# A change to a kernel

A Trainium2 kernel in raw Bass. Each change is traced through the code before it is run; then its result is given, and at the end why.

## The inputs

From the reference program:

~~~python
D_MODEL = 1024
BATCH = 1
SEQ = 1024
DEPTH = 1
EPS = 1e-6
MEM_LEN = 256
SSM_WIDTH = D_MODEL // 2
SSM_GROUP = 16
SSM_GROUPS = SSM_WIDTH // SSM_GROUP
SSM_STATE = 64
SGU_WIDTH = D_MODEL // 2
SGU_HEADS = 4
SGU_HEAD_DIM = SGU_WIDTH // SGU_HEADS
CHUNK = 128
XA_HEADS = 4
XA_HEAD_DIM = 128
XA_WIDTH = XA_HEADS * XA_HEAD_DIM
N_BRANCHES = 3
BRANCH_WIDTH = 512
IN_COLS = SSM_WIDTH + 2 * SGU_WIDTH + XA_WIDTH
N_GROUPS = 8
EXPERTS_PER_GROUP = 8
N_EXPERTS = N_GROUPS * EXPERTS_PER_GROUP
TOP_K = 2
D_FF_EXPERT = D_MODEL // 2
MOE_BLOCK = 128
kernel_name = "hybrid_s5_gmlp_memxattn_hmoe"
~~~

The reference program's inputs, by name, type and shape:

~~~text
x: float32 [1, 1024, 1024]
mem: float32 [1, 256, 1024]
g_mix: float32 [1, 1024]
g_mem: float32 [1, 1024]
w_in: float32 [1, 1024, 2048]
w_gate: float32 [1, 1024, 3072]
b_gate: float32 [1, 3072]
lam_re: float32 [1, 32, 64]
lam_im: float32 [1, 32, 64]
log_dt: float32 [1, 32]
b_re: float32 [1, 32, 64, 16]
b_im: float32 [1, 32, 64, 16]
c_re: float32 [1, 32, 16, 64]
c_im: float32 [1, 32, 16, 64]
d_skip: float32 [1, 512]
w_glu: float32 [1, 512, 1024]
b_glu: float32 [1, 1024]
g_sgu: float32 [1, 512]
w_spatial: float32 [1, 4, 128, 128]
b_spatial: float32 [1, 4, 128]
w_kv: float32 [1, 1024, 1024]
w_branch: float32 [1, 3, 512, 1024]
w_out: float32 [1, 1024, 1024]
g_ffn: float32 [1, 1024]
w_group: float32 [1, 1024, 8]
b_group: float32 [1, 8]
w_router: float32 [1, 1024, 64]
b_router: float32 [1, 64]
w1: float32 [1, 64, 1024, 512]
w3: float32 [1, 64, 1024, 512]
w2: float32 [1, 64, 512, 1024]
g_final: float32 [1024]
~~~

## The kernel

This version passes the check below. Parts that the changes do not touch are left out, as marked.

~~~python
from contextlib import ExitStack
import math
# ... lines 3 to 8 stand in the diff
ACT = mybir.ActivationFunctionType
AX = mybir.AxisListType
P = 128
D = 1024
KD = D // P
T = 1024
NT = T // P
HALF = 512
MEM = 256
NM = MEM // P
W = 512
KW = W // P
HEADS = 4
G = 32
GH = 16
NP_ = 64
PAIRS = G // 2
STEP = 8
CH = T // STEP
QUADS = 4
QP = PAIRS // QUADS
NG, PER = 8, 8
E = NG * PER
FF = 512
CAP = 64
SLOTS = 3
TURNS = -(-E // SLOTS)
UNITS = E + 2 * T // CAP
SLOT_UNITS = TURNS + 2 * T // CAP
ROUTES = E + NG
# ... lines 39 to 46 left out
def bc(ap, axis, n):
    x = ap.unsqueeze(axis)
    shape = list(x.shape)
    shape[axis] = n
    return x.broadcast_to(shape)
class Steps:
    def __init__(self, eng, sem):
        self.eng, self.sem, self.base, self.n = eng, sem, 0, 0
# ... lines 55 to 58 left out
    def enter(self, i, per):
        self.kept = self.base + self.n
        self.base, self.n = self.kept + i * per, 0
    def leave(self, turns, per):
        assert self.n == per, (self.n, per)
        self.base, self.n = self.kept + turns * per, 0
def program(nc, x, mem, g_mix, g_mem, w_in, w_gate, b_gate, lam_re, lam_im, log_dt, b_re, b_im,
# ... lines 66 to 68 left out
    with ctx:
        def sb(name, shape, dt=F32):
            return ctx.enter_context(nc.sbuf_tensor(name, shape, dt))
        def sem(name):
# ... lines 73 to 83 stand in the diff
        spatialT = sb("spatialT", [P, HEADS, P])
        ident = sb("ident", [P, P])
        gate_bias = sb("gate_bias", [P, 3, KD])
        gate_bias_now = sb("gate_bias_now", [P, 2, 3])
        glu_bias = sb("glu_bias", [P, 2 * KW])
        sgu_gain = sb("sgu_gain", [P, KW])
        route_bias = sb("route_bias", [P, ROUTES])
        table_mark = sb("table_mark", [P, 2])
# ... lines 92 to 105 left out
        nT = norm_store[:, :].rearrange("p (k t) -> p k t", k=KD)
# ... lines 107 to 112 left out
        YC = mid_store[:, 4096:8192].rearrange("c (s g j h) -> c g j s h", s=STEP, j=PAIRS, g=2)
        CO = [unit[n][:, 0:PAIRS * 9 * GH].rearrange("p (j t h) -> p j t h", j=PAIRS, t=9) for n in (4, 9)]
        bc_store = unit[4][:, 2304:2304 + 6 * 256].rearrange("p (n j h) -> p n j h", n=6, j=PAIRS)
        B_in = [bc_store[:, n] for n in (0, 1)]
        B_bar = [bc_store[:, n] for n in (2, 3)]
        C_t = [bc_store[:, n] for n in (4, 5)]
        lam_v = unit[9][:, 2304:2304 + 60 * PAIRS].rearrange("p (n j) -> p n j", n=60)
        power = [unit[9][:, 3264 + 144 * r:3264 + 144 * (r + 1)].rearrange("p (j t) -> p j t", j=PAIRS)
                 for r in range(2)]
        c_raw = unit[9][:, 3552:3552 + 512].rearrange("q (n p) -> q n p", n=4)
        BinT = unit[5][:, :].rearrange("p (j r q) -> p j r q", j=PAIRS, r=2)
# ... lines 124 to 131 stand in the diff
        rot_tmp = [unit[10][:, 2048 + 512 * n:2048 + 512 * (n + 1)].rearrange("p (j c) -> p j c", j=QP)
                   for n in range(4)]
        state = [gain_b[:, 512 * r:512 * (r + 1)].rearrange("p (j c) -> p j c", j=QP) for r in range(2)]
        ysT = unit[10][:, :].rearrange("p (k t) -> p k t", k=KW)
        ysT_phase = unit[10][:, :].rearrange("p (k c s) -> p k s c", k=KW, s=STEP)
        def tiles(n, k):
            return unit[n][:, :].rearrange("p (k n) -> p k n", k=k)
# ... lines 139 to 145 stand in the diff
        v_rows = mid_store[:, 4096:8192].rearrange("p (i c) -> p i c", i=NT)
        qT, uT = tiles(9, KW), tiles(9, KW)
# ... lines 148 to 160 stand in the diff
        hot = [unit[10][:, 512 * n:512 * (n + 1)].rearrange("p (i e) -> p i e", i=NT) for n in range(2)]
# ... lines 162 to 164 left out
        before = unit[10][:, 2560:2560 + (NT + 1) * E].rearrange("p (i e) -> p i e", i=NT + 1)
# ... lines 166 to 169 left out
        exp_out = unit[9][:, 3264:3336]
# ... lines 171 to 186 stand in the diff
        hid = gain_a[:, 768:1024]
        hidT = rows_norm[1][:, 0:256].rearrange("p (j t) -> p j t", j=2)
        y_rows = [rows_norm[1][:, 512:1024], lane_row[:, :], spatialT[:, :, :].rearrange("p h t -> p (h t)")]
# ... lines 190 to 196 left out
        act_filled, act_drained = sem("act_filled"), sem("act_drained")
        dve_filled, dve_drained = sem("dve_filled"), sem("dve_drained")
# ... lines 199 to 203 left out
        row_normed = [sem(f"row_normed{s}") for s in range(2)]
        row_turned = [sem(f"row_turned{s}") for s in range(2)]
        gains_loaded, ssm_loaded, bias_loaded = sem("gains_loaded"), sem("ssm_loaded"), sem("bias_loaded")
        gain_loaded = {n: sem(f"gain_{n}_loaded") for n in ("mem", "ffn", "final", "spatial")}
# ... lines 208 to 215 stand in the diff
        skip_made, state_made, y_gelued = sem("skip_made"), sem("state_made"), sem("y_gelued")
        max_made, probs_made = sem("max_made"), sem("probs_made")
        v_normed, v_root, branch_b = sem("v_normed"), sem("v_root"), sem("branch_b")
        gate_bias_picked = sem("gate_bias_picked")
        merged, xf_made, xf_stored = sem("merged"), sem("xf_made"), [sem(f"xf_stored{s}") for s in range(2)]
# ... lines 221 to 231 left out
        act_jobs, dve_jobs = {}, {}
        def plan(jobs, name, n):
            jobs[name] = sum(c for _, c in jobs.values()), n
        for family, rows in (
            (act_jobs, (("x", NT), ("ssm_proj", STEP), ("bin", 8), ("chunk_in", 8), ("ysT", STEP),
                        ("glu_b", 8), ("mem", NM), ("k", HEADS), ("vm", NM), ("scores", 2 * NT),
                        ("v", NT), ("u", 2 * KW), ("gates", 6 * KD), ("xfT", 2 * NT))),
            (dve_jobs, (("x", NT), ("c", 1), ("kernel", 8), ("chunks", 4 * QUADS),
                        ("glu_a", 8), ("mem", NM), ("q", 2 * KW), ("attend", 3 * NT), ("wT", 1),
# ... lines 241 to 244 left out
        def job(jobs, name, i=0):
            return jobs[name][0] + i
        def jobs_end(jobs, name):
            return jobs[name][0] + jobs[name][1]
        def out_job(i):
            return job(dve_jobs, "out", 3 * i - 1 if i else 0)
# ... lines 251 to 272 left out
        def _(sp):
            x_tiles = x[0].rearrange("(i p) d -> i p d", p=P)
            for i in range(NT):
                sp.dma_start(x_rows[:, i], x_tiles[i]).then_inc(x_row_loaded[i], 16)
# ... lines 277 to 282 stand in the diff
                n = (STEP - s) * GH
                sp.dma_start(toep[s * GH:(s + 1) * GH, :, s * GH:P], KT[:, :, 0:n]).then_inc(toep_made, 16)
            sp.wait_ge(act_filled, jobs_end(act_jobs, "ssm_proj"))
            sp.dma_start(w_glu_s, w_glu[0].rearrange("(k p) n -> p k n", p=P)).then_inc(w_loaded["glu"], 16)
# ... lines 287 to 290 left out
            sp.dma_start(w_q, columns(w_in[0], 3 * W, W)).then_inc(w_loaded["q"], 16)
            mem_tiles = mem[0].rearrange("(i p) d -> i p d", p=P)
            for i in range(NM):
                sp.wait_ge(row_normed[i], NT // 2)
# ... lines 295 to 332 stand in the diff
                            sp.dma_start(w13[s][z][:, k, :, n, :], src[:, k]).then_inc(up_loaded[s], 16)
            def expert_down(w_down, s):
                sp.dma_start(w2s[s], w_down.rearrange("e (k p) n -> p (e k) n", p=P)).then_inc(down_loaded[s], 16)
            def expert(at):
                return (w1[0][at], w3[0][at]), w2[0][at]
# ... lines 338 to 346 left out
            up, down = expert(bass.ds(0, 1))
            expert_up(up, 0)
            expert_down(down, 0)
            for i in range(2, NT):
                sp.wait_ge(dve_drained, out_job(i - 2) + 2)
                sp.dma_start(rows_in[i % 2][:, :], x_tiles[i]).then_inc(x_loaded[i % 2], 16)
            sp.wait_ge(dve_filled, out_job(NT - 1) + 2)
# ... lines 354 to 362 stand in the diff
                up, down = expert(bass.ds(e, 1))
                sp.wait_ge(per_slot["gu_ready"][s], first)
                expert_up(up, s)
# ... lines 366 to 379 left out
        def _(pool):
# ... lines 381 to 389 left out
            for z in range(2):
                rows = (E + z * (UNITS - E) // 2) * CAP
                for n in range(2):
                    a = rows + n * 4 * P
                    pool.dma_start(y_dram[a:a + 4 * P].rearrange("(p b) d -> p (b d)", p=P), unit[6][:, :]
                                   ).then_inc(results_cleared, 16)
# ... lines 396 to 408 stand in the diff
                           ).then_inc(gain_loaded["spatial"], 16)
            pool.wait_ge(dve_filled, jobs_end(dve_jobs, "chunks"))
            pool.dma_start(gain_b[:, :], bc(g_mem[0], 0, P)).then_inc(gain_loaded["mem"], 16)
            for s in range(2):
                pool.wait_ge(row_normed[s], NT // 2 + 1)
# ... lines 414 to 428 stand in the diff
                                    pattern=[[1, P]], channel_multiplier=-1).then_inc(masks_made, 1)
# ... lines 430 to 470 left out
        def _(pe):
# ... lines 472 to 475 left out
            def dve_bank_for(n):
                if n >= 4:
                    pe.wait_ge(dve_drained, n - 3)
                return dve_bank[n % 4]
            def accumulate(out_, pairs, first=True):
                for n, (stationary, moving) in enumerate(pairs):
# ... lines 482 to 487 stand in the diff
                return ins
            pe.wait_ge(consts_made, 3)
            for i in range(NT):
                pe.wait_ge(row_normed[i % 2], i // 2 + 1)
# ... lines 492 to 506 left out
            for q in range(QUADS):
                for g2 in range(2):
                    bank = dve_bank_for(job(dve_jobs, "kernel", 2 * q + g2))
                    lanes = slice(64 * g2, 64 * g2 + 64)
                    for j in range(QP):
                        for r in range(2):
# ... lines 513 to 519 stand in the diff
                     ).then_inc(act_filled, 1)
            pe.wait_ge(act_drained, jobs_end(act_jobs, "bin"))
# ... lines 522 to 602 left out
            for i in range(NT):
# ... lines 604 to 612 left out
                for h in range(HEADS):
                    for m in range(NM):
                        ins = nc.tensor.matmul(bank[:, h * P:(h + 1) * P], vm[:, m, h * P:(h + 1) * P],
                                               probsT[i % 2][:, 2 * h + m], start=m == 0, stop=m == 1)
                ins.then_inc(dve_filled, 1)
# ... lines 618 to 634 stand in the diff
            for i in range(NT):
                bank = dve_bank_for(job(dve_jobs, "mixing", i))
                for h in range(HEADS):
                    ins = nc.tensor.matmul(bank[:, h * P:(h + 1) * P], v_rows[:, i, h * P:(h + 1) * P],
                                           spatialT[:, h], start=True, stop=True)
# ... lines 640 to 670 stand in the diff
                pe.wait_ge(xf_made, i + 1)
# ... lines 672 to 720 left out
# ... lines 721 to 752 stand in the diff
            def mean_root(src, dump, s, width=D):
# ... lines 754 to 837 left out
            nc.scalar.activation(root[:, :], meansq[:, :], ACT.Sqrt, bias=consts[:, 0:1]).then_inc(v_root, 1)
            for n in range(2 * KW):
                m, z = n // 2, n % 2
# ... lines 841 to 854 stand in the diff
                act.wait_ge(dve_drained, out_job(i) + 2)
# ... lines 856 to 892 left out
        def _(dve):
# ... lines 894 to 919 left out
            def L(n, m=1):
                return lam_v[:, n] if m == 1 else lam_v[:, n:n + m]
# ... lines 922 to 959 left out
# ... lines 960 to 965 stand in the diff
# ... lines 966 to 978 left out
            def complex_mul(o, a, b, tmp, conj_a=False):
                tt(tmp[0], a[0], b[0], ALU.mult)
                tt(tmp[1], a[1], b[1], ALU.mult)
                tt(tmp[2], a[0], b[1], ALU.mult)
                tt(tmp[3], a[1], b[0], ALU.mult)
                tt(o[0], tmp[0], tmp[1], ALU.add if conj_a else ALU.subtract)
                tt(o[1], tmp[2], tmp[3], ALU.subtract if conj_a else ALU.add)
# ... lines 986 to 991 left out
            tmp3 = [lane_tmp(n, (P, PAIRS, GH)) for n in range(4)]
# ... lines 993 to 995 left out
            for r in range(2):
                step(v.tensor_copy(power[r][:, :, 1:2], L(40 + r).unsqueeze(2)))
            for have in (1, 2, 4):
                tmp = [lane_tmp(n, (P, PAIRS, have)) for n in range(4)]
# ... lines 1000 to 1005 stand in the diff
            v.tensor_copy(C_t[1], cbank[:, 1]).then_inc(dve_drained, 1)
            dve.wait_ge(dve_drained, job(dve_jobs, "c") + 1)
            for n in range(3):
                pw = [bc(power[r][:, :, 3 * n:3 * n + 3], 3, GH) for r in range(2)]
                ct = [bc(C_t[r], 2, 3) for r in range(2)]
                tmp = [prep_tmp[:, 1024 * k:1024 * k + 768].rearrange("p (j t h) -> p j t h", j=PAIRS, t=3)
# ... lines 1012 to 1017 left out
                tt(o[0], tmp[0], tmp[1], ALU.subtract)
                step(v.scalar_tensor_tensor(out=o[1].rearrange("p j t h -> p j (t h)"),
# ... lines 1020 to 1052 stand in the diff
                tt(rot_tmp[2], ph[0], banks[1], ALU.mult)
                v.tensor_tensor(rot_tmp[3], ph[1], banks[0], ALU.mult).then_inc(dve_drained, 2)
                dve.wait_ge(dve_drained, n + 2)
# ... lines 1056 to 1118 left out
            for i in range(NT):
# ... lines 1120 to 1128 left out
                drain("attend", 3 * i + 2, lambda bank: v.tensor_copy(
# ... lines 1130 to 1135 stand in the diff
            dve.wait_ge(gain_loaded["spatial"], 16)
            dve.wait_ge(act_drained, jobs_end(act_jobs, "u"))
            for i in range(NT):
                k = job(dve_jobs, "mixing", i)
                dve.wait_ge(dve_filled, k + 1)
                t_ = parts[0].rearrange("p (h t) -> p h t", h=HEADS)
# ... lines 1142 to 1146 left out
                v.tensor_tensor(u_, u_, t_, ALU.mult).then_inc(branch_b, 1)
# ... lines 1148 to 1167 stand in the diff
                s = i % 2
                dve.wait_ge(x_loaded[s], 16 * (2 + i // 2))
                for z in range(2):
                    n = out_job(i) + z
                    dve.wait_ge(dve_filled, n + 1)
                    cols = slice(z * HALF, (z + 1) * HALF)
# ... lines 1174 to 1307 left out
~~~

## The check

Each version is built for the chip and then run in the instruction-level simulator with its race detector on. The run must end, and the outputs must be finite and agree with the reference within bounds. A version can fail by a data race, a semaphore race, a deadlock, NaN or inf, wrong values, a read of memory that it has not written, or a refusal by the build. The simulator fills memory that was never written with NaN and refuses most reads of bytes that still belong to an earlier tile. The race detector takes semaphore waits and drains, with what follows from them, as order. Queue order serves between TensorE's matmuls and transposes, except in the row-tile case below; on another engine it does not order a compute instruction's write after an earlier compute instruction's read, whatever the distance. It also counts as data races, when nothing orders them, two engines on one PSUM bank and 32-partition quadrant, reads included; two matmuls from different row tiles of one tiling mode into one bank and quadrant; and two Pool instructions in which different Q7 cores both read or both write the same 16 partitions, the cores being counted from each operand's start partition. A wait on an engine's compute instruction covers its earlier compute instructions. Most reads of SBUF or PSUM bytes last written under another tensor's name are refused, padding included.

## Change 1, to the kernel above

~~~diff
--- before.py
+++ after.py
@@ -3,6 +3,7 @@
 import concourse.bass as bass
 from concourse import mybir
 F32 = mybir.dt.float32
+F32R = mybir.dt.float32r
 I32 = mybir.dt.int32
 U32 = mybir.dt.uint32
 ALU = mybir.AluOpType
@@ -73,11 +74,18 @@
             return ctx.enter_context(nc.semaphore(name))
         act_bank = [ctx.enter_context(nc.psum_tensor(f"act_bank{i}", [P, 512], F32)) for i in range(4)]
         dve_bank = [ctx.enter_context(nc.psum_tensor(f"dve_bank{i}", [P, 512], F32)) for i in range(4)]
-        norm_store = sb("norm_store", [P, KD * T])
-        mid_store = sb("mid_store", [P, 8192])
-        unit = {n: sb(f"unit{n}", [P, 4096]) for n in range(4, 11)}
-        rows_in = [sb(f"rows_in{s}", [P, D]) for s in range(2)]
-        rows_norm = [sb(f"rows_norm{s}", [P, D]) for s in range(2)]
+        rounded = {}
+        def store(name, columns):
+            at = -(-nc.sbuf_base // 32) * 32
+            whole = sb(name, [P, columns])
+            rounded[name] = nc.alloc_sbuf_tensor_at(f"{name}_rounded", [P, columns], F32R, offset=at)
+            return whole
+        norm_store = store("norm_store", KD * T)
+        mid_store = store("mid_store", 8192)
+        unit = {n: store(f"unit{n}", 4096) for n in range(4, 11)}
+        rows_store = sb("rows_store", [P, 4 * D])
+        rows_in = [rows_store[:, D * s:D * (s + 1)] for s in range(2)]
+        rows_norm = [rows_store[:, D * s:D * (s + 1)] for s in (2, 3)]
         gain_a = sb("gain_a", [P, D])
         gain_b = sb("gain_b", [P, D])
         lane_row = sb("lane_row", [P, W])
@@ -124,8 +132,9 @@
         toep = unit[6][:, :].rearrange("p (g q) -> p g q", g=G)
         Lmat = [unit[8][:, 2048 * r:2048 * (r + 1)].rearrange("p (j t h) -> p j t h", j=PAIRS, t=STEP)
                 for r in range(2)]
-        phase = [unit[8][:, 2048 * r:2048 * (r + 1)].rearrange("p (j c) -> p j c", j=PAIRS)
+        phase = [rows_store[:, 2048 * r:2048 * (r + 1)].rearrange("p (j c) -> p j c", j=PAIRS)
                  for r in range(2)]
+        phase_tmp = [b[:, HALF * n:HALF * (n + 1)] for b in (gain_a, gain_b) for n in range(2)]
         KT = unit[10][0:GH, :].rearrange("h (g t) -> h g t", g=G)
         prep_tmp = unit[10][:, :]
         UT = [unit[10][:, 1024 * s:1024 * (s + 1)].rearrange("p (g c) -> p g c", g=2 * QP) for s in range(2)]
@@ -139,7 +148,14 @@
         yT = [tiles(6, KW), tiles(9, KW), tiles(10, KW)]
         w_ssm, w_glu_s = tiles(7, KD), tiles(7, KW)
         w_k, w_vm, w_q = tiles(4, KD), tiles(5, KD), tiles(8, KD)
-        w_v, w_u = tiles(7, KD), tiles(4, KD)
+        def pair(plain, name, a, n, k):
+            return [t_[:, a:a + n].rearrange("p (k n) -> p k n", k=k) for t_ in (plain, rounded[name])]
+        nT_r = rounded["norm_store"][:, :].rearrange("p (k t) -> p k t", k=KD)
+        nT_rest, nT_rest_r = zip(*(pair(unit[n], f"unit{n}", 0, 4096, 4) for n in (8, 5)))
+        w_v, w_v_r = pair(unit[7], "unit7", 0, 4096, KD)
+        w_v_high, w_v_high_r = pair(unit[4], "unit4", 0, 4096, KD)
+        w_u, w_u_r = pair(mid_store, "mid_store", 0, 4096, KD)
+        w_u_high, w_u_high_r = pair(unit[7], "unit7", 0, 4096, KD)
         memT = mid_store[:, 0:2048].rearrange("p (k m) -> p k m", k=KD)
         kT = mid_store[:, 2048:3072].rearrange("p (h m) -> p h m", h=HEADS)
         vm = mid_store[:, 3072:4096].rearrange("p (m c) -> p m c", m=NM)
@@ -148,13 +164,13 @@
         probs = [rows_norm[s][:, :].rearrange("p (h m) -> p h m", h=HEADS) for s in range(2)]
         probsT = [rows_in[s][:, :].rearrange("p (b t) -> p b t", b=8) for s in range(2)]
         glu_gate = [rows_norm[s][:, 0:HALF] for s in range(2)]
-        w_gate_s = [unit[n][:, 0:3072].rearrange("p (k i c) -> p k i c", k=KD, i=3) for n in (8, 5)]
-        w_br_s = [unit[7][:, 1536 * s:1536 * (s + 1)].rearrange("p (i k c) -> p i k c", i=3, k=KW)
-                  for s in range(2)]
+        w_gate_s, w_gate_r = zip(*(pair(unit[4], "unit4", 2048 * s, 1024, KD) for s in range(2)))
+        w_gate_high, w_gate_high_r = zip(*(pair(unit[4], "unit4", 2048 * s + 1024, 1024, KD) for s in range(2)))
+        w_br_s = [unit[7][:, 512 * s:512 * (s + 1)].rearrange("p (k c) -> p k c", k=KW) for s in range(2)]
         gates = [b[:, HALF * n:HALF * (n + 1)] for b in rows_norm for n in range(2)]
         parts = [b[:, HALF * n:HALF * (n + 1)] for b in rows_in for n in range(2)]
         mergedT = mid_store[:, :].rearrange("p (k t) -> p k t", k=KD)
-        w_out_s = [unit[n][:, :].rearrange("p (k n) -> p k n", k=4) for n in (4, 8)]
+        w_out_s = [unit[n][:, :].rearrange("p (k n) -> p k n", k=4) for n in (8, 5)]
         xfT = [unit[9][:, 1024 * s:1024 * (s + 1)].rearrange("p (k t) -> p k t", k=KD) for s in range(2)]
         w_route = unit[9][:, 2048:2048 + KD * ROUTES].rearrange("p (k r) -> p k r", k=KD)
         logits = unit[9][:, 2688:2688 + NT * ROUTES].rearrange("p (i r) -> p i r", i=NT)
@@ -171,16 +187,15 @@
         cap_steps = small[:, 464:479]
         exp_in = small[:, 546:618]
         spatial_raw = mid_store[:, 0:512].rearrange("t (h s) -> t h s", h=HEADS)
-        prep_phase_tmp = unit[10][:, 2048:4096]
         square_x = [b[:, :] for b in rows_norm]
         square_dump = rows_norm[0][:, 0:HALF]
         cmp_store = unit[9][:, 0:2048]
         def up(ap):
             return ap.rearrange("p (k h w n) -> p k h w n", k=4, h=2, w=2)
-        w13 = [[up(unit[5][:, :]), up(unit[6][:, :])],
+        w13 = [[up(unit[4][:, :]), up(unit[6][:, :])],
                [up(mid_store[:, 0:4096]), up(mid_store[:, 4096:8192])],
                [up(unit[8][:, :]), up(unit[9][:, :])]]
-        w2s = [tiles(n, 4) for n in (7, 4, 10)]
+        w2s = [tiles(n, 4) for n in (7, 5, 10)]
         xg = [rows_in[0], rows_in[1], rows_norm[0]]
         xT = gain_a[:, 0:512].rearrange("p (k t) -> p k t", k=KD)
         silu_g = gain_a[:, 512:768]
@@ -208,8 +223,13 @@
         spatial_loaded, spatial_masked = sem("spatial_loaded"), sem("spatial_masked")
         idx_copied = [sem(f"idx_copied{s}") for s in range(SLOTS)]
         w_loaded = {n: sem(f"w_{n}_loaded") for n in
-                    ("ssm", "glu", "k", "vm", "q", "v", "u", "out_lo", "out_hi", "route")}
-        gate_loaded = [sem(f"gate_loaded{s}") for s in range(2)]
+                    ("ssm", "glu", "k", "vm", "q", "v", "u", "out0", "out1", "out2", "out3", "route")}
+        nT_copied = [sem(f"nT_copied{k}") for k in range(KD)]
+        nT_split, v_split, u_high_made, u_split = (sem(n) for n in ("nT_split", "v_split", "u_high_made", "u_split"))
+        gate_loaded, gate_split, branch_loaded = ([sem(f"{n}{s}") for s in range(2)] for n in
+                                                  ("gate_loaded", "gate_split", "branch_loaded"))
+        powers_made, states_in_made = sem("powers_made"), sem("states_in_made")
+        phase_seeded, phases_made = sem("phase_seeded"), sem("phases_made")
         sin_args, sin_made, tables_made, toep_made = (
             sem("sin_args"), sem("sin_made"), sem("tables_made"), sem("toep_made"))
         toep_cleared, results_cleared = sem("toep_cleared"), sem("results_cleared")
@@ -277,6 +297,32 @@
             def columns(w, a, n):
                 return w[:, a:a + n].rearrange("(k p) n -> p k n", p=P)
             sp.dma_start(w_ssm, columns(w_in[0], 0, W)).then_inc(w_loaded["ssm"], 16)
+            for n, v in enumerate((lam_re, lam_im)):
+                for g2 in range(2):
+                    sp.dma_start(lam_v[64 * g2:64 * g2 + 64, n], v[0].rearrange("(g j) p -> g p j", g=2)[g2],
+                                  allow_slow_non_contiguous=True).then_inc(ssm_loaded, 16)
+            for g2 in range(2):
+                sp.dma_start(lam_v[64 * g2:64 * g2 + 64, 2], bc(log_dt[0].rearrange("(g j) -> g j", g=2)[g2], 0, 64),
+                              allow_slow_non_contiguous=True).then_inc(ssm_loaded, 16)
+            for n, v in enumerate((b_re, b_im)):
+                for g2 in range(2):
+                    sp.dma_start(B_in[n][64 * g2:64 * g2 + 64], v[0].rearrange("(g j) p h -> g p j h", g=2)[g2]
+                                  ).then_inc(ssm_loaded, 16)
+            for n, v in enumerate((c_re, c_im)):
+                for z in range(2):
+                    for g2 in range(2):
+                        sp.dma_start(c_raw[:, 2 * n + z, 64 * g2:64 * g2 + 64],
+                                      v[0].rearrange("(g z j) h p -> z g (j h) p", z=2, g=2)[z, g2]
+                                      ).then_inc(ssm_loaded, 16)
+            sp.dma_start(lane_row[:, :], bc(d_skip[0], 0, P)).then_inc(bias_loaded, 16)
+            sp.dma_start(gate_bias[:, :, :], b_gate[0].rearrange("(i m p) -> p i m", i=3, p=P),
+                          allow_slow_non_contiguous=True).then_inc(bias_loaded, 16)
+            sp.dma_start(glu_bias[:, :], b_glu[0].rearrange("(m p) -> p m", p=P),
+                          allow_slow_non_contiguous=True).then_inc(bias_loaded, 16)
+            sp.dma_start(sgu_gain[:, :], g_sgu[0].rearrange("(m p) -> p m", p=P),
+                          allow_slow_non_contiguous=True).then_inc(bias_loaded, 16)
+            sp.dma_start(route_bias[:, 0:NG], bc(b_group[0], 0, P)).then_inc(bias_loaded, 16)
+            sp.dma_start(route_bias[:, NG:], bc(b_router[0], 0, P)).then_inc(bias_loaded, 16)
             sp.wait_ge(dve_drained, jobs_end(dve_jobs, "kernel"))
             sp.wait_ge(results_cleared, 16 * 4)
             for s in range(STEP):
@@ -295,38 +341,29 @@
                 sp.dma_start(rows_in[i][:, :], mem_tiles[i]).then_inc(x_loaded[i], 16)
             sp.wait_ge(dve_filled, jobs_end(dve_jobs, "glu_a"))
             sp.dma_start(w_v, columns(w_in[0], 2 * W, W)).then_inc(w_loaded["v"], 16)
-            sp.wait_ge(act_filled, jobs_end(act_jobs, "k"))
+            sp.wait_ge(act_filled, jobs_end(act_jobs, "vm"))
+            sp.wait_ge(dve_filled, jobs_end(dve_jobs, "q"))
+            for k in range(KD):
+                sp.dma_start(nT_rest[k // 4][:, k % 4], nT[:, k]).then_inc(nT_copied[k], 16)
+            sp.wait_ge(dve_filled, jobs_end(dve_jobs, "wT"))
             sp.dma_start(w_u, columns(w_in[0], W, W)).then_inc(w_loaded["u"], 16)
             gate_cols = w_gate[0].rearrange("(k p) (i m c) -> m i p k c", p=P, i=3, m=KD)
             branch_cols = w_branch[0].rearrange("i (k p) (m c) -> m i p k c", p=P, m=KD)
-            def gate_weights(m, s):
-                for i in range(3):
-                    sp.dma_start(w_gate_s[s][:, :, i], m(gate_cols)[i]).then_inc(gate_loaded[s], 16)
-            def branch_weights(m, s):
-                for i in range(3):
-                    sp.dma_start(w_br_s[s][:, i], m(branch_cols)[i]).then_inc(gate_loaded[s], 16)
-            sp.wait_ge(act_filled, jobs_end(act_jobs, "vm"))
-            gate_weights(lambda a: a[1], 1)
-            sp.wait_ge(dve_filled, jobs_end(dve_jobs, "q"))
-            gate_weights(lambda a: a[0], 0)
-            sp.wait_ge(act_filled, jobs_end(act_jobs, "v"))
-            for s in range(2):
-                branch_weights(lambda a: a[s], s)
-            sp.wait_ge(act_filled, jobs_end(act_jobs, "u"))
-            w_out_rows = w_out[0].rearrange("(z k p) n -> z p k n", z=2, p=P)
-            sp.dma_start(w_out_s[0], w_out_rows[0]).then_inc(w_loaded["out_lo"], 16)
-            with sp.Fori(1, KD // 2) as t:
-                for s in range(2):
-                    def tile_m(a):
-                        return a[bass.ds(2 * t + s, 1)].rearrange("m i p k c -> (m i) p k c")
-                    sp.wait_ge(act_filled, t * 12 + (job(act_jobs, "gates", 6 * s + 6) - 12))
-                    gate_weights(tile_m, s)
-                    sp.wait_ge(dve_filled, t * 12 + (job(dve_jobs, "branches", 6 * s + 6) - 12))
-                    branch_weights(tile_m, s)
-            sp.wait_ge(act_filled, job(act_jobs, "gates", 6 * (KD - 1)))
-            sp.dma_start(w_out_s[1], w_out_rows[1]).then_inc(w_loaded["out_hi"], 16)
-            def expert_up(w_up, s):
-                for z in range(2):
+            with sp.Fori(0, KD // 2) as t:
+                for j in range(6):
+                    def item(a):
+                        return a[bass.ds(2 * t + j // 3, 1)].rearrange("m i p k c -> (m i) p k c")[j % 3]
+                    sp.wait_ge(act_filled, t * 12 + (job(act_jobs, "gates", 2 * j) - 2))
+                    sp.dma_start(w_gate_s[j % 2], item(gate_cols)).then_inc(gate_loaded[j % 2], 16)
+                    sp.wait_ge(dve_filled, t * 12 + (job(dve_jobs, "branches", 2 * j) - 2))
+                    sp.dma_start(w_br_s[j % 2], item(branch_cols)).then_inc(branch_loaded[j % 2], 16)
+            sp.wait_ge(act_filled, jobs_end(act_jobs, "gates"))
+            w_out_rows = w_out[0].rearrange("(n k p) c -> n p k c", n=4, p=P)
+            for n in range(4):
+                sp.dma_start(w_out_s[n // 2][:, 2 * (n % 2):2 * (n % 2) + 2], w_out_rows[n]
+                             ).then_inc(w_loaded[f"out{n}"], 16)
+            def expert_up(w_up, s, halves=(0, 1)):
+                for z in halves:
                     for n in range(2):
                         src = w_up[n].rearrange("e (z k p) (h n) -> (e z) p k h n", z=2, p=P, h=2)[z]
                         for k in range(4):
@@ -354,9 +391,10 @@
             up, down = expert(bass.ds(1, 1))
             expert_up(up, 1)
             expert_down(down, 1)
+            up, down = expert(bass.ds(2, 1))
+            expert_up(up, 2, halves=(0,))
             sp.wait_ge(routed, 1)
-            up, down = expert(bass.ds(2, 1))
-            expert_up(up, 2)
+            expert_up(up, 2, halves=(1,))
             expert_down(down, 2)
             def refill(e, s):
                 first = sp.value_load(spans[0:1, 0, bass.ds(e, 1)], min_val=0, max_val=SLOT_UNITS)
@@ -396,13 +434,37 @@
             nc.gpsimd.iota(token_id[:, :], [[P, NT]], base=0, channel_multiplier=1).then_inc(masks_made, 1)
             step(nc.gpsimd.memset(unit_tokens[:, :], 0))
             pool.dma_start(table_rows, unit_tokens[:, :]).then_inc(table_cleared, 16)
+            def complex_mul(o, x, y, tmp):
+                for dst, a, b, op in ((tmp[0], x[0], y[0], ALU.mult), (tmp[1], x[1], y[1], ALU.mult),
+                                      (tmp[2], x[0], y[1], ALU.mult), (tmp[3], x[1], y[0], ALU.mult),
+                                      (o[0], tmp[0], tmp[1], ALU.subtract), (o[1], tmp[2], tmp[3], ALU.add)):
+                    step(nc.gpsimd.tensor_tensor(dst, a, b, op))
+            for s in range(2):
+                pool.wait_ge(row_normed[s], NT // 2)
+            pool.wait_ge(phase_seeded, 2)
+            def double_phases(have):
+                for a in range(0, have, 32):
+                    n = min(32, have - a)
+                    complex_mul([phase[r][:, :, have + a:have + a + n] for r in range(2)],
+                                [phase[r][:, :, have - 1:have].broadcast_to([P, PAIRS, n]) for r in range(2)],
+                                [phase[r][:, :, a:a + n] for r in range(2)],
+                                [b[:, 0:PAIRS * n].rearrange("p (j c) -> p j c", j=PAIRS) for b in phase_tmp])
+            for have in (1, 2, 4, 8, 16):
+                double_phases(have)
+            pool.wait_ge(powers_made, 1)
+            for s in range(STEP):
+                complex_mul([Lmat[r][:, :, s] for r in range(2)],
+                            [power[r][:, :, STEP - 1 - s:STEP - s].broadcast_to([P, PAIRS, GH]) for r in range(2)],
+                            B_bar, [b[:, 0:PAIRS * GH].rearrange("p (j h) -> p j h", j=PAIRS) for b in phase_tmp])
+            pool.sem_inc(states_in_made, 1)
+            for have in (32, 64):
+                double_phases(have)
+            pool.sem_inc(phases_made, 1)
             pool.wait_ge(bias_loaded, 16 * N_BIAS)
             for s in range(STEP):
                 pool.wait_ge(act_drained, job(act_jobs, "ssm_proj", s) + 1)
                 nc.gpsimd.tensor_tensor(YC_phase[:, s].rearrange("c (g h) -> c g h", g=G), XC_phase[:, s],
                                         lane_row[:, :].rearrange("c (g h) -> c g h", g=G), ALU.mult).then_inc(skip_made, 1)
-            for s in range(2):
-                pool.wait_ge(row_normed[s], NT // 2)
             pool.dma_start(gain_a[:, :], bc(g_ffn[0], 0, P)).then_inc(gain_loaded["ffn"], 16)
             pool.wait_ge(skip_made, STEP)
             pool.dma_start(lane_row[:, :], bc(b_spatial[0].rearrange("h t -> (h t)"), 0, P)
@@ -414,15 +476,41 @@
             pool.dma_start(gain_b[:, :], bc(g_final, 0, P)).then_inc(gain_loaded["final"], 16)
             pool.wait_ge(act_filled, jobs_end(act_jobs, "vm"))
             pool.dma_start(spatial_raw, w_spatial[0].rearrange("h t s -> t h s")).then_inc(spatial_loaded, 16)
+            pool.wait_ge(act_filled, jobs_end(act_jobs, "k"))
+            pool.wait_ge(w_loaded["v"], 16)
+            for k in range(KD):
+                step(nc.gpsimd.tensor_copy(w_v_high_r[:, k], w_v[:, k]))
+                step(nc.gpsimd.tensor_tensor(w_v_r[:, k], w_v[:, k], w_v_high[:, k], ALU.subtract))
+            pool.sem_inc(v_split, 1)
+            for k in range(KD):
+                pool.wait_ge(nT_copied[k], 16)
+                rest, rest_r = (x_[k // 4][:, k % 4] for x_ in (nT_rest, nT_rest_r))
+                step(nc.gpsimd.tensor_copy(nT_r[:, k], rest))
+                step(nc.gpsimd.tensor_tensor(rest_r, rest, nT[:, k], ALU.subtract))
+            pool.sem_inc(nT_split, 1)
             pool.wait_ge(dve_drained, jobs_end(dve_jobs, "wT"))
             nc.gpsimd.affine_select(out=spatialT[:, :, :], in_=spatialT[:, :, :], compare_op=ALU.is_ge, fill=0.0,
                                     base=0, pattern=[[0, HEADS], [1, P]], channel_multiplier=-1
                                     ).then_inc(spatial_masked, 1)
+            for k in range(KD):
+                pool.wait_ge(u_high_made, k + 1)
+                nc.gpsimd.tensor_tensor(w_u_r[:, k], w_u[:, k], w_u_high[:, k], ALU.subtract
+                                        ).then_inc(u_split, 1)
             with pool.Fori(0, KD // 2) as t:
-                for s in range(2):
-                    pool.wait_ge(act_drained, t * 12 + (job(act_jobs, "gates", 6 * s + 6) - 12))
-                    nc.gpsimd.tensor_copy(gate_bias_now[:, s], gate_bias[:, :, bass.ds(2 * t + s, 1)].rearrange(
-                        "p i m -> p (i m)")).then_inc(gate_bias_picked, 1)
+                step.enter(t, 6)
+                for j in range(6):
+                    m = j // 3
+                    if j % 3 == 0:
+                        pool.wait_ge(act_drained, t * 12 + (job(act_jobs, "gates", 6 * m + 6) - 12))
+                        nc.gpsimd.tensor_copy(gate_bias_now[:, m], gate_bias[:, :, bass.ds(2 * t + m, 1)].rearrange(
+                            "p i m -> p (i m)")).then_inc(gate_bias_picked, 1)
+                    pool.wait_ge(act_filled, t * 12 + (job(act_jobs, "gates", 2 * j) - 2))
+                    pool.wait_ge(gate_loaded[j % 2], (t * 3 + (j // 2 + 1)) * 16)
+                    high, rest = w_gate_high[j % 2], w_gate_s[j % 2]
+                    pool.nop(nofuse=True)
+                    step(nc.gpsimd.tensor_copy(w_gate_high_r[j % 2], rest))
+                    nc.gpsimd.tensor_tensor(w_gate_r[j % 2], rest, high, ALU.subtract).then_inc(gate_split[j % 2], 1)
+                step.leave(KD // 2, 6)
             pool.wait_ge(dve_filled, jobs_end(dve_jobs, "branches"))
             step(nc.gpsimd.memset(ones, 1.0))
             nc.gpsimd.affine_select(out=lower, in_=ones, compare_op=ALU.is_gt, fill=0.0, base=0,
@@ -482,6 +570,11 @@
                     ins = nc.tensor.matmul(out_, stationary, moving, start=first and n == 0,
                                            stop=n == len(pairs) - 1)
                 return ins
+            def split_product(stationary, moving):
+                (sh, sr), (mh, mr) = stationary, moving
+                return [(sh, mh), (sh, mr), (sr, mh)]
+            def nT_parts(k, cols):
+                return nT_r[:, k, cols], nT_rest_r[k // 4][:, k % 4, cols]
             def turn(bank, blocks, rows=P):
                 for n, block_ in enumerate(blocks):
                     ins = nc.tensor.transpose(bank[:, n * rows:(n + 1) * rows], block_, ident[0:rows, 0:rows])
@@ -513,7 +606,7 @@
                             ins = nc.tensor.matmul(bank[0:GH, j * P:(j + 1) * P], B_bar[r][lanes, q * QP + j],
                                                    CO[r][lanes, q * QP + j, 0:STEP], start=r == 0, stop=r == 1)
                     ins.then_inc(dve_filled, 1)
-            pe.wait_ge(tables_made, 2)
+            pe.wait_ge(states_in_made, 1)
             for n in range(8):
                 bank = act_bank_for(job(act_jobs, "bin", n))
                 turn(bank, [Lmat[r][:, 2 * n + j].rearrange("p t h -> p (t h)") for j in range(2) for r in range(2)]
@@ -618,17 +711,24 @@
             pe.wait_ge(spatial_loaded, 16)
             bank = dve_bank_for(job(dve_jobs, "wT"))
             turn(bank, [spatial_raw[:, h] for h in range(HEADS)]).then_inc(dve_filled, 1)
-            pe.wait_ge(w_loaded["v"], 16)
+            pe.wait_ge(nT_split, 1)
+            pe.wait_ge(v_split, 1)
             for i in range(NT):
                 bank = act_bank_for(job(act_jobs, "v", i))
-                ins = accumulate(bank[:, :], [(nT[:, k, i * P:(i + 1) * P], w_v[:, k]) for k in range(KD)])
+                ins = accumulate(bank[:, :], [p_ for k in range(KD) for p_ in split_product(
+                    nT_parts(k, slice(i * P, (i + 1) * P)), (w_v_high_r[:, k], w_v_r[:, k]))])
                 ins.then_inc(act_filled, 1)
-            pe.wait_ge(w_loaded["u"], 16)
             for m in range(KW):
                 for z in range(2):
                     bank = act_bank_for(job(act_jobs, "u", 2 * m + z))
-                    ins = accumulate(bank[:, :], [(w_u[:, k, m * P:(m + 1) * P], nT[:, k, z * HALF:(z + 1) * HALF])
-                                                  for k in range(KD)])
+                    rows, cols = slice(m * P, (m + 1) * P), slice(z * HALF, (z + 1) * HALF)
+                    for k in range(KD):
+                        if m == z == 0:
+                            pe.wait_ge(u_split, k + 1)
+                        passes = split_product((w_u_high_r[:, k, rows], w_u_r[:, k, rows]), nT_parts(k, cols))
+                        for n, (stationary, moving) in enumerate(passes):
+                            ins = nc.tensor.matmul(bank[:, :], stationary, moving, start=k == 0 and n == 0,
+                                                   stop=k == KD - 1 and n == 2)
                     ins.then_inc(act_filled, 1)
             pe.wait_ge(spatial_masked, 1)
             pe.wait_ge(v_normed, 1)
@@ -640,31 +740,37 @@
                 ins.then_inc(dve_filled, 1)
             pe.wait_ge(branch_b, NT)
             with pe.Fori(0, KD // 2) as t:
-                for s in range(2):
-                    pe.wait_ge(gate_loaded[s], (t + 1) * 96)
+                for j in range(6):
+                    s, i = j % 2, j % 3
                     for z in range(2):
                         cols = slice(z * HALF, (z + 1) * HALF)
-                        for i in range(3):
-                            n = 6 * s + 3 * z + i
-                            g = job(act_jobs, "gates", n)
-                            pe.wait_ge(act_drained, t * 12 + (g - 3))
-                            ins = accumulate(act_bank[g % 4][:, :], [(w_gate_s[s][:, k, i], nT[:, k, cols]) for k in range(KD)])
-                            ins.then_inc(act_filled, 1)
-                            b = job(dve_jobs, "branches", n)
-                            pe.wait_ge(dve_drained, t * 12 + (b - 3))
-                            ins = accumulate(dve_bank[b % 4][:, :], [(w_br_s[s][:, i, k], yT[i][:, k, cols]) for k in range(KW)])
+                        if z == 0:
+                            pe.wait_ge(gate_split[s], t * 3 + (j // 2 + 1))
+                        g = job(act_jobs, "gates", 2 * j + z)
+                        pe.wait_ge(act_drained, t * 12 + (g - 3))
+                        ins = accumulate(act_bank[g % 4][:, :], [p_ for k in range(KD) for p_ in split_product(
+                            (w_gate_high_r[s][:, k], w_gate_r[s][:, k]), nT_parts(k, cols))])
+                        ins.then_inc(act_filled, 1)
+                        if z == 0:
+                            pe.wait_ge(branch_loaded[s], (t * 3 + (j // 2 + 1)) * 16)
+                        b = job(dve_jobs, "branches", 2 * j + z)
+                        pe.wait_ge(dve_drained, t * 12 + (b - 3))
+                        ins = accumulate(dve_bank[b % 4][:, :], [(w_br_s[s][:, k], yT[i][:, k, cols]) for k in range(KW)])
+                        ins.then_inc(dve_filled, 1)
+            pe.wait_ge(merged, 2 * KD)
+            def project(i):
+                banks = [dve_bank_for(out_job(i) + z) for z in range(2)]
+                for k in range(KD):
+                    if i == 0 and k % 2 == 0:
+                        pe.wait_ge(w_loaded[f"out{k // 2}"], 16)
+                    for z in range(2):
+                        ins = nc.tensor.matmul(banks[z][:, :], mergedT[:, k, i * P:(i + 1) * P],
+                                               w_out_s[k // 4][:, k % 4, z * HALF:(z + 1) * HALF],
+                                               start=k == 0, stop=k == KD - 1)
+                        if k == KD - 1:
                             ins.then_inc(dve_filled, 1)
-            pe.wait_ge(merged, 2 * KD)
-            pe.wait_ge(w_loaded["out_lo"], 16)
-            pe.wait_ge(w_loaded["out_hi"], 16)
+            project(0)
             pe.wait_ge(w_loaded["route"], 32)
-            def project(i):
-                for z in range(2):
-                    bank = dve_bank_for(out_job(i) + z)
-                    ins = accumulate(bank[:, :], [(mergedT[:, k, i * P:(i + 1) * P],
-                                                   w_out_s[k // 4][:, k % 4, z * HALF:(z + 1) * HALF]) for k in range(KD)])
-                    ins.then_inc(dve_filled, 1)
-            project(0)
             for i in range(NT):
                 if i + 1 < NT:
                     project(i + 1)
@@ -721,32 +827,6 @@
         def _(act):
             step = Steps(act, act_step)
             act.dma_start(gain_a[:, :], bc(g_mix[0], 0, P)).then_inc(gains_loaded, 16)
-            for n, v in enumerate((lam_re, lam_im)):
-                for g2 in range(2):
-                    act.dma_start(lam_v[64 * g2:64 * g2 + 64, n], v[0].rearrange("(g j) p -> g p j", g=2)[g2],
-                                  allow_slow_non_contiguous=True).then_inc(ssm_loaded, 16)
-            for g2 in range(2):
-                act.dma_start(lam_v[64 * g2:64 * g2 + 64, 2], bc(log_dt[0].rearrange("(g j) -> g j", g=2)[g2], 0, 64),
-                              allow_slow_non_contiguous=True).then_inc(ssm_loaded, 16)
-            for n, v in enumerate((b_re, b_im)):
-                for g2 in range(2):
-                    act.dma_start(B_in[n][64 * g2:64 * g2 + 64], v[0].rearrange("(g j) p h -> g p j h", g=2)[g2]
-                                  ).then_inc(ssm_loaded, 16)
-            for n, v in enumerate((c_re, c_im)):
-                for z in range(2):
-                    for g2 in range(2):
-                        act.dma_start(c_raw[:, 2 * n + z, 64 * g2:64 * g2 + 64],
-                                      v[0].rearrange("(g z j) h p -> z g (j h) p", z=2, g=2)[z, g2]
-                                      ).then_inc(ssm_loaded, 16)
-            act.dma_start(lane_row[:, :], bc(d_skip[0], 0, P)).then_inc(bias_loaded, 16)
-            act.dma_start(gate_bias[:, :, :], b_gate[0].rearrange("(i m p) -> p i m", i=3, p=P),
-                          allow_slow_non_contiguous=True).then_inc(bias_loaded, 16)
-            act.dma_start(glu_bias[:, :], b_glu[0].rearrange("(m p) -> p m", p=P),
-                          allow_slow_non_contiguous=True).then_inc(bias_loaded, 16)
-            act.dma_start(sgu_gain[:, :], g_sgu[0].rearrange("(m p) -> p m", p=P),
-                          allow_slow_non_contiguous=True).then_inc(bias_loaded, 16)
-            act.dma_start(route_bias[:, 0:NG], bc(b_group[0], 0, P)).then_inc(bias_loaded, 16)
-            act.dma_start(route_bias[:, NG:], bc(b_router[0], 0, P)).then_inc(bias_loaded, 16)
             act.wait_ge(consts_made, 3)
             def drained(ins):
                 ins.then_inc(act_drained, 1)
@@ -841,14 +921,14 @@
                 drain("u", n, uT[:, m, z * HALF:(z + 1) * HALF], ACT.Gelu_apprx_tanh)
             with act.Fori(0, KD // 2) as t:
                 for n in range(12):
-                    s, i = n // 6, n % 3
+                    m, i = n // 6, n // 2 % 3
                     g, b = job(act_jobs, "gates", n), job(dve_jobs, "branches", n)
                     act.wait_ge(act_filled, t * 12 + (g + 1))
                     act.wait_ge(dve_drained, t * 12 + (b - 3))
                     if n % 6 == 0:
-                        act.wait_ge(gate_bias_picked, t * 2 + (s + 1))
+                        act.wait_ge(gate_bias_picked, t * 2 + (m + 1))
                     drained(nc.scalar.activation(gates[n % 4], act_bank[g % 4][:, :], ACT.Sigmoid,
-                                                 bias=gate_bias_now[:, s, i:i + 1]))
+                                                 bias=gate_bias_now[:, m, i:i + 1]))
             act.wait_ge(merged, 2 * KD)
             for i in range(NT):
                 s = i % 2
@@ -960,6 +1040,8 @@
             ts(L(34, 2), L(34, 2), -2.0, ALU.mult)
             mac(L(36, 2), L(SIN, 2), 2.0, L(COS, 2), ALU.mult, ALU.mult)
             ts(L(38, 2), L(34, 2), 1.0, ALU.add)
+            for r, n in enumerate((39, 37)):
+                v.tensor_copy(phase[r][:, :, 0:1], L(n).unsqueeze(2)).then_inc(phase_seeded, 1)
             tt(L(40), L(26), L(38), ALU.mult)
             tt(L(41), L(26), L(36), ALU.mult)
             tt(L(42), L(26), L(34), ALU.mult)
@@ -1000,6 +1082,7 @@
                 complex_mul([power[r][:, :, have + 1:2 * have + 1] for r in range(2)],
                             [power[r][:, :, have:have + 1].broadcast_to([P, PAIRS, have]) for r in range(2)],
                             [power[r][:, :, 1:have + 1] for r in range(2)], tmp)
+            v.memset(table_mark[:, 1:2], 0.0).then_inc(powers_made, 1)
             dve.wait_ge(dve_filled, job(dve_jobs, "c") + 1)
             cbank = dve_bank[job(dve_jobs, "c") % 4][:, :].rearrange("p (r j h) -> p r j h", r=2, j=PAIRS)
             step(v.tensor_copy(C_t[0], cbank[:, 0]))
@@ -1020,33 +1103,18 @@
                                             in0=tmp[2].rearrange("p j t h -> p j (t h)"), scalar=-1.0,
                                             in1=tmp[3].rearrange("p j t h -> p j (t h)"), op0=ALU.mult, op1=ALU.subtract))
             v.memset(table_mark[:, 0:1], 0.0).then_inc(tables_made, 1)
-            for s in range(STEP):
-                pw = [power[r][:, :, STEP - 1 - s:STEP - s].broadcast_to([P, PAIRS, GH]) for r in range(2)]
-                complex_mul([Lmat[r][:, :, s] for r in range(2)], pw, B_bar, tmp3)
-            v.memset(table_mark[:, 1:2], 0.0).then_inc(tables_made, 1)
             for n in range(8):
                 drain("kernel", n, lambda bank: v.tensor_copy(
                     KT[:, PAIRS * (n % 2) + QP * (n // 2):PAIRS * (n % 2) + QP * (n // 2 + 1)],
                     bank[0:GH, :].rearrange("h (j t) -> h j t", j=QP)))
-            dve.wait_ge(act_filled, jobs_end(act_jobs, "bin"))
-            dve.wait_ge(toep_made, 16 * STEP)
-            step(v.tensor_copy(phase[0][:, :, 0:1], L(39).unsqueeze(2)))
-            step(v.tensor_copy(phase[1][:, :, 0:1], L(37).unsqueeze(2)))
-            have = 1
-            while have < CH:
-                for a in range(0, have, 32):
-                    n = min(32, have - a)
-                    tmp = [prep_phase_tmp[:, 512 * k:512 * k + PAIRS * n].rearrange("p (j c) -> p j c", j=PAIRS)
-                           for k in range(4)]
-                    complex_mul([phase[r][:, :, have + a:have + a + n] for r in range(2)],
-                                [phase[r][:, :, have - 1:have].broadcast_to([P, PAIRS, n]) for r in range(2)],
-                                [phase[r][:, :, a:a + n] for r in range(2)], tmp)
-                have *= 2
             for q in range(QUADS):
                 pairs = slice(q * QP, (q + 1) * QP)
                 ph = [phase[r][:, pairs] for r in range(2)]
                 n = job(dve_jobs, "chunks", 4 * q)
                 banks = [dve_bank[(n + r) % 4][:, :].rearrange("p (j c) -> p j c", j=QP) for r in range(2)]
+                if q == 0:
+                    dve.wait_ge(phases_made, 1)
+                    dve.wait_ge(toep_made, 16 * STEP)
                 dve.wait_ge(dve_filled, n + 2)
                 tt(rot_tmp[0], ph[0], banks[0], ALU.mult)
                 tt(rot_tmp[1], ph[1], banks[1], ALU.mult)
@@ -1130,6 +1198,10 @@
                     yT[2][:, :, i * P:(i + 1) * P], bank[:, :].rearrange("p (h t) -> p h t", h=HEADS)))
             drain("wT", 0, lambda bank: v.tensor_copy(
                 spatialT[:, :, :], bank[:, :].rearrange("p (h t) -> p h t", h=HEADS)))
+            dve.wait_ge(w_loaded["u"], 16)
+            dve.wait_ge(act_filled, jobs_end(act_jobs, "v"))
+            for k in range(KD):
+                v.tensor_copy(w_u_high_r[:, k], w_u[:, k]).then_inc(u_high_made, 1)
             dve.wait_ge(v_root, 1)
             inverse_root(0, NT)
             v.tensor_tensor(v_rows, v_rows, bc(rstd[:, :], 2, W), ALU.mult).then_inc(v_normed, 1)
@@ -1148,20 +1220,25 @@
                 dve.wait_ge(branch_b, i + 1)
             with dve.Fori(0, KD // 2) as t:
                 step.enter(t, 4)
-                for s in range(2):
-                    for z in range(2):
-                        for i in range(3):
-                            n = 6 * s + 3 * z + i
-                            g, b = job(act_jobs, "gates", n), job(dve_jobs, "branches", n)
-                            dve.wait_ge(dve_filled, t * 12 + (b + 1))
-                            dve.wait_ge(act_drained, t * 12 + (g + 1))
-                            v.tensor_tensor(parts[i], dve_bank[b % 4][:, :], gates[n % 4], ALU.mult
-                                            ).then_inc(dve_drained, 1)
-                        dve.wait_ge(dve_drained, t * 12 + (b + 1))
-                        step(v.tensor_tensor(parts[0], parts[0], parts[1], ALU.add))
-                        v.tensor_tensor(mergedT[:, bass.ds(t * 2 + s, 1), z * HALF:(z + 1) * HALF].rearrange(
-                            "p m t -> p (m t)"), parts[0], parts[2], ALU.add).then_inc(merged, 1)
-                        dve.wait_ge(merged, t * 4 + (2 * s + z + 1))
+                sums = 0
+                for n in range(12):
+                    m, i, z = n // 6, n // 2 % 3, n % 2
+                    g, b = job(act_jobs, "gates", n), job(dve_jobs, "branches", n)
+                    dst = mergedT[:, bass.ds(t * 2 + m, 1), z * HALF:(z + 1) * HALF].rearrange("p m t -> p (m t)")
+                    dve.wait_ge(dve_filled, t * 12 + (b + 1))
+                    dve.wait_ge(act_drained, t * 12 + (g + 1))
+                    if i == 0:
+                        v.tensor_tensor(dst, dve_bank[b % 4][:, :], gates[n % 4], ALU.mult).then_inc(dve_drained, 1)
+                        continue
+                    v.tensor_tensor(parts[n % 2], dve_bank[b % 4][:, :], gates[n % 4], ALU.mult).then_inc(dve_drained, 1)
+                    dve.wait_ge(dve_drained, t * 12 + (b + 1))
+                    ins = v.tensor_tensor(dst, dst, parts[n % 2], ALU.add)
+                    if i == 1:
+                        step(ins)
+                    else:
+                        ins.then_inc(merged, 1)
+                        sums += 1
+                        dve.wait_ge(merged, t * 4 + sums)
                 step.leave(KD // 2, 4)
             dve.wait_ge(gain_loaded["ffn"], 16)
             def residual(i):
~~~

### Trace

1. The hunks, in diff order:
 - `F32R` is added. `store` places a float32r tensor named `{name}_rounded` over `norm_store`, `mid_store` and `unit4` to `unit10`. `rows_in` and `rows_norm` become slices of one `rows_store`.
 - `phase` moves from `unit[8]` to `rows_store`, and `phase_tmp` lies in `gain_a` and `gain_b`.
 - `pair` gives plain and rounded views. The U, gate, output and expert weights move to other stores.
 - Semaphores are added, among them `nT_copied`, `gate_split`, `branch_loaded`, `powers_made` and `phases_made`.
 - SP takes over the small loads from ACT, copies nT into units 8 and 5, and streams gate weights per item. Half of expert 2 is loaded before `routed`.
 - Pool doubles the phases, builds `Lmat`, and splits `w_v`, `nT`, `w_u` and the gate weights.
 - PE runs three float32r passes per product. ACT and DVE follow the new gate order, and DVE makes the high part of U.

2. Phase doubling. DVE seeds column 0 with `phase_seeded` incremented twice, and Pool waits for 2. At `have`=1, column 1 is column 0 times column 0. At 16, columns 16 to 31 are made. At 64, `a` is 0 then 32, which fills 64 to 127. Each temporary holds 16·32 = 512 columns, exactly one `HALF`. `gain_a` is free after both `row_normed` reach `NT // 2`. The DVE seed's order after the last x-row writes of `rows_norm` rests on left-out lines and is not judged.

3. `Lmat`. Pool waits `powers_made`, and `B_bar` precedes the powers in DVE's code. PE now waits `states_in_made` before turning `Lmat`, in place of `tables_made` 2. All Pool operands start at partition 0, so each Q7 core keeps its own 16 partitions. Closed by `pool.sem_inc(states_in_made, 1)`, which follows a stepped instruction.

4. Does DVE use phases too early? At q=0 it waits `phases_made` and `toep_made`. `state` in `gain_b` is written only after that, when Pool has finished with `phase_tmp`. Closed.

5. V and nT buffers. `w_v_high` takes unit 4 after `act_filled` reaches the end of "k", when `w_k` has been read. The nT copies take units 8 and 5 after "vm" and "q". Pool overwrites `nT` for each k only after `nT_copied[k]` reaches 16. PE waits `nT_split` and `v_split`. The synchronization closes here.

6. Names on the same lines, k=0. `step(nc.gpsimd.tensor_copy(w_v_high_r[:, k], w_v[:, k]))` writes unit 4, columns 0 to 511, under `unit4_rounded`. The source `w_v` came by DMA under `unit7`, the name it is read under. The next line is `tensor_tensor(w_v_r[:, k], w_v[:, k], w_v_high[:, k], ALU.subtract)`. Its third operand is the first member of `pair(unit[4], "unit4", ...)`, the plain tensor `unit4`. Do the bytes still belong to `unit4`? Their last writer is the copy just before, under `unit4_rounded`. The step orders the two instructions but does not change the name. The check refuses most reads of bytes last written under another tensor's name.

7. Could `pair` return two views of one tensor? `store` calls `sb(name, ...)` for the plain one and `nc.alloc_sbuf_tensor_at(f"{name}_rounded", ..., F32R, offset=at)` for the other: two tensors, two names, one address. No printed line rewrites unit 4 under `unit4` between copy and subtraction. The suspicion is not closed.

8. The pattern recurs. `nT[:, k]` is read as `norm_store` after `nT_r` wrote it as `norm_store_rounded`. `w_u_high` is read as `unit7` after DVE wrote `w_u_high_r`. `w_gate_high` is read as `unit4` after `w_gate_high_r`. For all k from 0 to 7 and all gate items the high part is read under the plain name. The PE operands, by contrast, are all rounded names with rounded writers.

9. U. `w_u` enters `mid_store` after "wT", so `memT`, `kT`, `vm` and `spatial_raw` are finished. DVE writes unit 7 only after `act_filled` reaches the end of "v". PE waits `u_split` at k+1 during the first product. No wait cycle appears: V needs Pool's splits, which need loads issued before the wait on "wT".

10. Gate stream. For t=0, j=0, `job("gates", 0) - 2` is met before U ends, and unit 4's V data is then dead. For j=2 the wait is the first gate job plus 2, so both halves of item 0 are done before slot 0 is refilled. For t=3, j=5, slot 1 waits for item 21's two products; Pool wants `gate_loaded[1]` and PE `gate_split[1]` at 12 items, matching 3·3+3. Branch slots wait for DVE-bank products in the same way. Unit 7's U data was read before mixing on PE's queue.

11. Gate biases. At t=1, m=0 Pool waits `act_drained` through the first six gates of t=0. Those items were already split, so Pool cannot block them. ACT waits `gate_bias_picked` at 2t+m+1. Closed.

12. DVE merge. The twelve n give four with i=1, matching `step.enter(t, 4)`, and four `merged` increments. `dst` is written at i=0 and read at i=1 after the wait on `dve_drained` at b+1, which covers the earlier write. The four merged sums over t=0 to 3 total 16, PE's `2 * KD`. Closed.

13. Operands and output. Pool touches only SBUF, as the Trainium skill requires of GpSimd. Each product stays in one 512-column fp32 bank, and `start` is set on its first pass only. `w_out_s` in units 8 and 5 waits until all gates have consumed the nT rest. Half of expert 2 enters unit 8 after the projections. Whether the builder accepts an overlaid float32r tensor is not shown.

14. Weighing. The gate and merge counts close, and no deadlock shows. The seed's order is unseen. The cross-name read in step 6 is met on every schedule, at the first k of the V split, before any output exists. The simulator would be expected to refuse that subtraction, provided the build accepts the overlay. The forecast is a refused read.

Verdict before the run: it reads memory that it has not written, or goes out of bounds (chance of passing: 27 in 100).

### Result

The version read memory that it had not written, or went out of bounds.

~~~text
RuntimeError: Attempt to read data for sbuf tensor unit4 (id: 10) accessed memory that's potentially conflicting with
  - unit4_rounded_51 (line 81, 
~~~

## Trying a fix

Step 6 found it: the message names `unit4` read over `unit4_rounded_51`, and is cut after line 81. Step 8 lists the same slip for `nT`, `w_u_high` and `w_gate_high`. Each subtraction has to read the high part through its rounded view, the name that PE already uses.

~~~diff
--- before.py
+++ after.py
@@ -481,5 +481,5 @@
             for k in range(KD):
                 step(nc.gpsimd.tensor_copy(w_v_high_r[:, k], w_v[:, k]))
-                step(nc.gpsimd.tensor_tensor(w_v_r[:, k], w_v[:, k], w_v_high[:, k], ALU.subtract))
+                step(nc.gpsimd.tensor_tensor(w_v_r[:, k], w_v[:, k], w_v_high_r[:, k], ALU.subtract))
             pool.sem_inc(v_split, 1)
             for k in range(KD):
@@ -487,5 +487,5 @@
                 rest, rest_r = (x_[k // 4][:, k % 4] for x_ in (nT_rest, nT_rest_r))
                 step(nc.gpsimd.tensor_copy(nT_r[:, k], rest))
-                step(nc.gpsimd.tensor_tensor(rest_r, rest, nT[:, k], ALU.subtract))
+                step(nc.gpsimd.tensor_tensor(rest_r, rest, nT_r[:, k], ALU.subtract))
             pool.sem_inc(nT_split, 1)
             pool.wait_ge(dve_drained, jobs_end(dve_jobs, "wT"))
@@ -495,5 +495,5 @@
             for k in range(KD):
                 pool.wait_ge(u_high_made, k + 1)
-                nc.gpsimd.tensor_tensor(w_u_r[:, k], w_u[:, k], w_u_high[:, k], ALU.subtract
+                nc.gpsimd.tensor_tensor(w_u_r[:, k], w_u[:, k], w_u_high_r[:, k], ALU.subtract
                                         ).then_inc(u_split, 1)
             with pool.Fori(0, KD // 2) as t:
@@ -507,5 +507,5 @@
                     pool.wait_ge(act_filled, t * 12 + (job(act_jobs, "gates", 2 * j) - 2))
                     pool.wait_ge(gate_loaded[j % 2], (t * 3 + (j // 2 + 1)) * 16)
-                    high, rest = w_gate_high[j % 2], w_gate_s[j % 2]
+                    high, rest = w_gate_high_r[j % 2], w_gate_s[j % 2]
                     pool.nop(nofuse=True)
                     step(nc.gpsimd.tensor_copy(w_gate_high_r[j % 2], rest))
~~~

All four subtractions now read bytes under the name that last wrote them, while the loaded operand keeps its plain name. Shapes, addresses, waits and counts stay. The new risk is a Pool subtraction with one F32 and one F32R input, which the build might refuse or the simulator might read differently. The order of the phase seed against left-out writes of the rows remains unseen. Neither outweighs the cured fault. Chance of passing: 77 in 100.

The patched version passed the check.

The pass confirms that naming the rounded views ends the refusal, and that build and simulator accept F32 and F32R inputs in one Pool subtraction. It does not prove the four hunks singly; the patched version was not run on a chip. Addresses, waits and order are unchanged, so the patch only quiets the check about names. It gives up no overlap and no part of the change.

## Why change 1 failed

The check's own text decides: most reads of bytes last written under another tensor's name are refused. Before the change these buffers had only their plain tensors, and PE read `nT`, `w_v`, `w_u` and `w_gate_s` under those names.

A chip would not be harmed by this read: by the code both names share one address, and `step` or `u_high_made` orders copy before subtraction. Only the checker objects; a chip was not run.

The trace in hindsight. The forecast was right. Step 6 decided it, and step 7 shut the one escape, that `pair` might return one tensor. Step 8 found the siblings that the repair also changes.

Step 3's order of `B_bar` before the powers and step 4's timing of the `state` writes rest on left-out lines; step 2 says so of its seed.

Step 13's doubt about the overlaid float32r tensor is settled: the kernel was built and reached a read. The patched version's pass settles the remaining timing doubts for the simulator only. The trace named no second fault.

To carry over. Where a change lays a second tensor under another name over the same SBUF bytes, follow the writers by tensor name and check that each read uses the name of the last write before it.
